# A change to a kernel

A Trainium2 kernel in Tile. Each change is traced through the code before it is run; then its result is given, and at the end why.

## The reference

~~~python
import numpy as np
def setup_inputs():
    batch, seq, d_model, r = 16, 512, 768, 16
    return {
        "x": np.random.randn(batch, seq, d_model).astype(np.float32),
        "A": np.random.randn(d_model, r).astype(np.float32) * 0.1,
        "B": np.random.randn(r, d_model).astype(np.float32) * 0.1,
        "scale": 0.5,
    }
def reference(x: np.ndarray, A: np.ndarray, B: np.ndarray, scale: float) -> np.ndarray:
    lora = np.matmul(np.matmul(x, A), B)
    return (x + scale * lora).astype(np.float32)
import numpy as _np_drawn
_drawn = setup_inputs
def setup_inputs():
    _np_drawn.random.seed(5108608)
    return _drawn()
~~~

## The kernel

This version passes the check below.

~~~python
from contextlib import ExitStack
import concourse.bass as bass
import concourse.tile as tile
from concourse import bass_utils, mybir
from concourse.bass import ds, ts
from concourse._compat import with_exitstack
MM_DT = mybir.dt.float16
PARTS = [8, 8, 16, 16, 16]
GROUP = 8
SUB = 4
APART = 4
SETS, SET = 3, 4
@with_exitstack
def kernel_body(
    ctx: ExitStack,
    tc: tile.TileContext,
    x: bass.AP,
    A: bass.AP,
    B: bass.AP,
    scale: bass.AP,
    out: bass.AP,
):
    nc = tc.nc
    fp32 = mybir.dt.float32
    P = 128
    Q = 32
    NQ = P // Q
    x2 = x.flatten_outer_dims()
    out2 = out.flatten_outer_dims()
    T, D = x2.shape
    R = A.shape[1]
    NC = D // 64
    NG = sum(PARTS) // GROUP
    PAIRS = GROUP // 2
    assert sum(PARTS) * P == T and NG * GROUP == sum(PARTS)
    sc = float(scale)
    def sb(name, shape, dtype):
        return nc.alloc_sbuf_tensor(name, shape, dtype).ap()
    def ps(name, shape):
        return nc.alloc_psum_tensor(name, shape, fp32).ap()
    ROOM = sum(PARTS[:-1])
    x_all = sb("x_sb", [P, ROOM, D], fp32)
    a_rows = sb("a_rows", [P, 64 * R], fp32)
    a_t = sb("a_t", [P, 2, R, Q], fp32)
    w_one = sb("w_one", [Q, NC, 2, R], MM_DT)
    b_rows = sb("b_rows", [P, D], fp32)
    b_half = sb("b_half", [P, D], MM_DT)
    pick = sb("pick", [P, NQ, Q], MM_DT)
    w_bd = sb("w_bd", [P, NC, 2, P], MM_DT)
    b_mm = sb("b_mm", [P, D], MM_DT)
    xn = sb("xn", [P, GROUP, D], MM_DT)
    xt = sb("xt", [P, GROUP, D], MM_DT)
    y_bd = sb("y_bd", [P, GROUP, P], MM_DT)
    lora = [ps(f"lora_ps{i}", [P, 2, D]) for i in range(2)]
    y_ps = ps("ps_yt", [P, GROUP, Q])
    sems = []
    def sem(name):
        sems.append(nc.alloc_semaphore(name))
        return sems[-1]
    parts = []
    where = []
    tok = 0
    for i, S in enumerate(PARTS):
        parts.append(tok)
        where += [(i, s) for s in range(S)]
        tok += S * P
    def memory(t2, i, s, n):
        S = PARTS[i]
        return t2[ds(parts[i], S * P), :].rearrange("(p s) d -> p s d", s=S)[:, ds(s, n), :]
    def held(i, s, n):
        return tiles(where.index((i, s)), n)
    def tiles(t, n):
        return x_all[:, ds(t % ROOM, n), :]
    LOADS = [
        (0, 0, 2), (0, 2, 6), (1, 0, 8), (2, 0, 8), (2, 8, 8), (3, 0, 16), (4, 0, 8), (4, 8, 8)
    ]
    s_load = [sem(f"s_load{k}") for k in range(len(LOADS))]
    def load_of(t):
        i, s = where[t]
        return next(k for k, ld in enumerate(LOADS) if ld[0] == i and ld[1] <= s < ld[1] + ld[2])
    assert SETS * SET == NC
    s_a, s_b = sem("s_a"), sem("s_b")
    s_ready, s_brows, s_pick = sem("s_ready"), sem("s_brows"), sem("s_pick")
    s_w, s_bh, s_bp, s_bm = sem("s_w"), sem("s_bh"), sem("s_bp"), sem("s_bm")
    s_first, s_narrow, s_turned, s_taken = sem("s_first"), sem("s_narrow"), sem("s_turned"), sem("s_taken")
    s_y, s_spread, s_lora = sem("s_y"), sem("s_spread"), sem("s_lora")
    s_free = [sem(f"s_free{p}") for p in range(PAIRS)]
    s_out0, s_out1, s_raise = sem("s_out0"), sem("s_out1"), sem("s_raise")
    s_sum, s_out = tc.alloc_semaphore("s_sum"), tc.alloc_semaphore("s_out")
    MMS = 2 * NC
    STORES = [(0, 0, 8), (1, 0, 8), (2, 0, 16), (3, 0, 16), (4, 0, 16)]
    STORED = [where.index((i, s + n - 1)) // GROUP for i, s, n in STORES]
    section = ExitStack()
    section.enter_context(tc.tile_critical(sync_engine=mybir.EngineType.Pool, no_gpsimd_drain=True))
    def on_sync(e):
        def load(k):
            ld = LOADS[k]
            e.dma_start(out=held(*ld), in_=memory(x2, *ld)).then_inc(s_load[k], 16)
        def summed(k):
            e.wait_ge(s_sum, k + 1)
            if STORED[k] + 1 < NG:
                e.sem_inc(s_free[PAIRS - 1], 1)
        def store(k, done):
            st = STORES[k]
            e.dma_start(out=memory(out2, *st), in_=held(*st)).then_inc(done, 16)
        load(0)
        load(1)
        e.wait_ge(s_ready, 1)
        blocks = A.rearrange("(c e) r -> c (e r)", e=64)
        for c in range(SETS):
            e.dma_start(
                out=a_rows[c : SET * SET : SET, :], in_=blocks[ds(c * SET, SET), :]
            ).then_inc(s_a, 16)
        e.wait_ge(s_brows, 1)
        e.dma_start(out=b_rows[0 : R * APART : APART, :], in_=B).then_inc(s_b, 16)
        for k in range(2, len(LOADS) - 2):
            load(k)
        for p in range(2, PAIRS):
            e.sem_inc(s_free[p], 1)
        summed(0)
        summed(1)
        e.wait_ge(s_lora, 2 * PAIRS + 2)
        store(0, s_out0)
        store(1, s_out1)
        e.wait_ge(s_out0, 16)
        load(len(LOADS) - 2)
        e.wait_ge(s_out1, 16)
        load(len(LOADS) - 1)
        for k in range(2, len(STORES)):
            summed(k)
            if k == 2:
                e.wait_ge(s_raise, 6)
            if k + 1 < len(STORES):
                store(k, s_out)
    here = set()
    def narrowed(e, copy, g, first, n=SUB):
        t = g * GROUP + first
        for k in dict.fromkeys(load_of(t + k) for k in range(n)):
            if (e, k) not in here:
                here.add((e, k))
                e.wait_ge(s_load[k], 16)
        if g:
            e.wait_ge(s_taken, g)
        ins = copy(out=xn[:, ds(first, n), :], in_=tiles(t, n))
        ins.then_inc(s_narrow if g else s_first if first else s_a, 1)
    def on_gpsimd(e):
        e.memset(a_rows[0:Q], 0.0).then_inc(s_ready, 1)
        e.memset(b_rows, 0.0).then_inc(s_brows, 1)
        e.memset(pick, 0.0).then_inc(s_pick, 1)
        e.memset(w_bd.rearrange("p c k m -> p (c k m)").bitcast(fp32), 0.0)
        e.memset(y_bd.rearrange("p s m -> p (s m)").bitcast(fp32), 0.0).then_inc(s_ready, 1)
        e.wait_ge(s_pick, 1)
        e.affine_select(
            out=pick, in_=pick, compare_op=mybir.AluOpType.not_equal, fill=1.0, base=0,
            pattern=[[0, NQ], [-APART, Q]], channel_multiplier=1,
        ).then_inc(s_pick, 1)
        narrowed(e, e.tensor_copy, 0, 0, SUB // 2)
        e.wait_ge(s_pick, 2)
        e.wait_ge(s_b, 16)
        e.tensor_copy(out=b_half, in_=b_rows).then_inc(s_bh, 1)
        e.wait_ge(s_ready, 3)
        e.tensor_copy(
            out=w_one.rearrange("i (c e) k r -> i c e (k r)", c=SETS),
            in_=a_t[0:Q].rearrange("i k r (e c) -> i c e (k r)", c=SET)[:, 0:SETS, 0:SET, :],
        ).then_inc(s_w, 1)
        e.wait_ge(s_w, 1)
        for b in range(NQ):
            e.tensor_copy(
                out=w_bd[ds(b * Q, Q), :, :, ds(b * Q, R)], in_=w_one
            ).then_inc(s_w, 1)
            e.wait_ge(s_w, b + 2)
        for g in range(1, NG):
            narrowed(e, e.tensor_copy, g, SUB)
    def on_scalar(e):
        narrowed(e, e.copy, 0, SUB // 2, SUB // 2)
        narrowed(e, e.copy, 0, SUB)
        e.wait_ge(s_bp, 1)
        e.copy(out=b_mm, in_=lora[0][:, 0, :]).then_inc(s_bm, 1)
        for g in range(NG):
            if g + 1 < NG:
                narrowed(e, e.copy, g + 1, 0)
            e.wait_ge(s_y, g + 1)
            for b in range(NQ):
                q = ds(b * Q, Q)
                last = e.mul(out=y_bd[q, :, q], in_=y_ps[q, :, :], mul=sc)
                if b == 0 and g + 1 < NG:
                    last.then_inc(s_narrow, 1)
            last.then_inc(s_spread, 1)
    def on_vector(e):
        e.wait_ge(s_a, SETS * 16 + 1)
        e.transpose(
            out=a_t[0:Q].rearrange("i k r c -> i (k r) c"),
            in_=a_rows[0:Q].rearrange("c (i k r) -> c (k r) i", k=2, r=R),
        ).then_inc(s_ready, 1)
        def turned(first, n):
            ts = [v[:, ds(first, n), :].bitcast(fp32) for v in (xt, xn)]
            return e.transpose(out=ts[0], in_=ts[1])
        def summed(g, p):
            xs = tiles(g * GROUP + 2 * p, 2)
            e.wait_ge(s_lora, g * PAIRS + p + 1)
            ins = e.tensor_tensor(out=xs, in0=xs, in1=lora[p % 2], op=mybir.AluOpType.add)
            if p + 1 == PAIRS and g in STORED:
                ins.then_inc(s_sum, 1)
            elif g + 1 < NG or p + 2 < PAIRS:
                ins.then_inc(s_free[p], 1)
        for h in range(2):
            e.wait_ge(s_first, h + 1)
            ins = turned(h * SUB, SUB)
        ins.then_inc(s_turned, 1)
        for g in range(NG):
            if g + 1 < NG:
                e.wait_ge(s_narrow, 3 * (g + 1))
                turned(0, GROUP).then_inc(s_turned, 1)
            for p in range(PAIRS):
                summed(g, p)
    def on_tensor(e):
        xv = xt.rearrange("p s (c j k) -> p s c j k", c=NC, k=2)
        def projected(first, last):
            for m in range(first, last):
                c, k = divmod(m, 2)
                mm = e.matmul(
                    y_ps, w_bd[:, c, k, :], xv[:, :, c, :, k],
                    start=(m == 0), stop=(m == MMS - 1),
                )
                if m == 0:
                    mm.then_inc(s_turned, -1)
                if m == 1:
                    mm.then_inc(s_taken, 1)
                if m == MMS - 1:
                    mm.then_inc(s_y, 1)
        def raised(p):
            if p == 0:
                e.wait_ge(s_spread, 1)
            free = s_free[(p + 2) % PAIRS]
            e.wait_ge(free, 1)
            t = lora[p % 2]
            mms = []
            for k in range(2):
                for n0, w in ((0, 512), (512, 256)) if k == 0 else ((0, 256), (256, 512)):
                    mms.append(e.matmul(
                        t[:, k, ds(n0, w)], y_bd[:, 2 * p + k, :], b_mm[:, ds(n0, w)],
                        start=True, stop=True,
                    ))
            if p == 0:
                mms[0].then_inc(s_raise, 1)
                mms[2].then_inc(s_spread, -1)
            mms[1].then_inc(free, -1)
            mms[-1].then_inc(s_lora, 1)
        e.wait_ge(s_pick, 2)
        e.wait_ge(s_bh, 1)
        for n0, w in ((0, 512), (512, 256)):
            last = e.matmul(
                lora[0][:, 0, ds(n0, w)], pick.rearrange("p b r -> p (b r)"),
                b_half[:, ds(n0, w)], start=True, stop=True,
            )
        last.then_inc(s_bp, 1)
        e.wait_ge(s_w, 1 + NQ)
        e.wait_ge(s_turned, 1)
        projected(0, MMS)
        e.wait_ge(s_bm, 1)
        with e.Fori(0, NG - 1):
            raised(0)
            raised(1)
            e.wait_ge(s_turned, 1)
            projected(0, MMS // 2)
            raised(2)
            raised(3)
            projected(MMS // 2, MMS)
        for p in range(PAIRS):
            raised(p)
    on_sync(nc.sync)
    on_gpsimd(nc.gpsimd)
    on_scalar(nc.scalar)
    on_vector(nc.vector)
    on_tensor(nc.tensor)
    nums = [s.num for s in sems]
    assert nums == list(range(nums[0], nums[0] + len(nums)))
    nc.gpsimd.wait_ge(s_sum, len(STORED))
    nc.gpsimd.sem_clear(range(nums[0], nums[-1] + 1))
    section.close()
    with tc.tile_critical(sync_engine=mybir.EngineType.PE, no_gpsimd_drain=True) as so_far:
        nc.tensor.wait_ge(s_out, (len(STORES) - 3) * 16)
    last = nc.sync.dma_start(out=memory(out2, *STORES[-1]), in_=held(*STORES[-1]))
    tc.add_manual_dep(
        last.ins, so_far.name,
        mybir.DependencyInfo(mybir.DependencyClass.NoSync, mybir.DependencyReason.SCHED_ONLY),
    )
_INS = ['x', 'A', 'B', 'scale']
_OUTS = [((16, 512, 768), 'float32')]
_NUMBERS = {'scale': 0.5}
def kernel(**inputs):
    import numpy as _np
    import concourse.bacc as _bacc
    import concourse.tile as _tile
    from concourse import mybir as _mybir
    from concourse.bass_utils import run_bass_kernel_spmd as _run
    nc = _bacc.Bacc("TRN2", target_bir_lowering=False, num_devices=1)
    arrays, args = {}, []
    for name in _INS:
        if name in _NUMBERS:
            args.append(_NUMBERS[name])
            continue
        a = _np.ascontiguousarray(inputs[name])
        if a.dtype.kind in "iu":
            a = a.astype(_np.int64)
        arrays[f"in_{name}_dram"] = a
        args.append(nc.dram_tensor(f"in_{name}_dram", a.shape, _mybir.dt.from_np(a.dtype), kind="ExternalInput").ap())
    for i, (shape, dtype) in enumerate(_OUTS):
        dt = _mybir.dt.from_np(_np.dtype(dtype))
        args.append(nc.dram_tensor(f"out_{i}_dram", shape, dt, kind="ExternalOutput").ap())
    with _tile.TileContext(nc) as tc:
        kernel_body(tc, *args)
    r = _run(nc, [arrays], core_ids=[0])
    got = tuple(r.results[0][f"out_{i}_dram"] for i in range(len(_OUTS)))
    return got[0]
~~~

## The check

Each version is built for the chip and then run in the instruction-level simulator with its race detector on. The run must end, and the outputs must be finite and agree with the reference within bounds. A version can fail by a data race, a semaphore race, a deadlock, NaN or inf, wrong values, a read of memory that it has not written, or a refusal by the build. The simulator fills memory that was never written with NaN and refuses most reads of bytes that still belong to an earlier tile. Tile gives a tile its slot at its first write; tiles of one tag take their slots in the order in which the code first writes them, while other ready work may be reordered; a deadlock over slots is found when the kernel is built.

## Change 1, to the kernel above

~~~diff
--- before.py
+++ after.py
@@ -51,6 +51,7 @@
     xn = sb("xn", [P, GROUP, D], MM_DT)
     xt = sb("xt", [P, GROUP, D], MM_DT)
     y_bd = sb("y_bd", [P, GROUP, P], MM_DT)
+    moved = sb("moved", [P, 2, 2, D], fp32)
     lora = [ps(f"lora_ps{i}", [P, 2, D]) for i in range(2)]
     y_ps = ps("ps_yt", [P, GROUP, Q])
     sems = []
@@ -86,6 +87,7 @@
     s_y, s_spread, s_lora = sem("s_y"), sem("s_spread"), sem("s_lora")
     s_free = [sem(f"s_free{p}") for p in range(PAIRS)]
     s_out0, s_out1, s_raise = sem("s_out0"), sem("s_out1"), sem("s_raise")
+    s_end = sem("s_end")
     s_sum, s_out = tc.alloc_semaphore("s_sum"), tc.alloc_semaphore("s_out")
     MMS = 2 * NC
     STORES = [(0, 0, 8), (1, 0, 8), (2, 0, 16), (3, 0, 16), (4, 0, 16)]
@@ -98,8 +100,6 @@
             e.dma_start(out=held(*ld), in_=memory(x2, *ld)).then_inc(s_load[k], 16)
         def summed(k):
             e.wait_ge(s_sum, k + 1)
-            if STORED[k] + 1 < NG:
-                e.sem_inc(s_free[PAIRS - 1], 1)
         def store(k, done):
             st = STORES[k]
             e.dma_start(out=memory(out2, *st), in_=held(*st)).then_inc(done, 16)
@@ -126,12 +126,13 @@
         load(len(LOADS) - 2)
         e.wait_ge(s_out1, 16)
         load(len(LOADS) - 1)
-        for k in range(2, len(STORES)):
+        for k in range(2, len(STORES) - 1):
             summed(k)
+            e.wait_ge(s_raise, STORED[k] + 2)
             if k == 2:
-                e.wait_ge(s_raise, 6)
-            if k + 1 < len(STORES):
-                store(k, s_out)
+                e.wait_ge(s_narrow, 3 * 6)
+            store(k, s_out)
+        e.sem_inc(s_end, 1)
     here = set()
     def narrowed(e, copy, g, first, n=SUB):
         t = g * GROUP + first
@@ -143,6 +144,13 @@
             e.wait_ge(s_taken, g)
         ins = copy(out=xn[:, ds(first, n), :], in_=tiles(t, n))
         ins.then_inc(s_narrow if g else s_first if first else s_a, 1)
+    LAST = PAIRS - 1
+    def added(e, g):
+        xs = tiles(g * GROUP + 2 * LAST, 2)
+        e.wait_ge(s_lora, (g + 1) * PAIRS + 2)
+        ins = e.tensor_tensor(out=xs, in0=xs, in1=moved[:, g % 2], op=mybir.AluOpType.add)
+        if g in STORED:
+            ins.then_inc(s_sum, 1)
     def on_gpsimd(e):
         e.memset(a_rows[0:Q], 0.0).then_inc(s_ready, 1)
         e.memset(b_rows, 0.0).then_inc(s_brows, 1)
@@ -171,6 +179,9 @@
             e.wait_ge(s_w, b + 2)
         for g in range(1, NG):
             narrowed(e, e.tensor_copy, g, SUB)
+            if g > 1:
+                added(e, g - 2)
+        added(e, NG - 2)
     def on_scalar(e):
         narrowed(e, e.copy, 0, SUB // 2, SUB // 2)
         narrowed(e, e.copy, 0, SUB)
@@ -179,13 +190,18 @@
         for g in range(NG):
             if g + 1 < NG:
                 narrowed(e, e.copy, g + 1, 0)
-            e.wait_ge(s_y, g + 1)
+            if g:
+                e.wait_ge(s_lora, g * PAIRS)
+            else:
+                e.wait_ge(s_y, 1)
             for b in range(NQ):
                 q = ds(b * Q, Q)
                 last = e.mul(out=y_bd[q, :, q], in_=y_ps[q, :, :], mul=sc)
                 if b == 0 and g + 1 < NG:
                     last.then_inc(s_narrow, 1)
             last.then_inc(s_spread, 1)
+            if g:
+                e.copy(out=moved[:, (g - 1) % 2], in_=lora[LAST % 2]).then_inc(s_free[LAST], 1)
     def on_vector(e):
         e.wait_ge(s_a, SETS * 16 + 1)
         e.transpose(
@@ -199,8 +215,8 @@
             xs = tiles(g * GROUP + 2 * p, 2)
             e.wait_ge(s_lora, g * PAIRS + p + 1)
             ins = e.tensor_tensor(out=xs, in0=xs, in1=lora[p % 2], op=mybir.AluOpType.add)
-            if p + 1 == PAIRS and g in STORED:
-                ins.then_inc(s_sum, 1)
+            if p == LAST:
+                ins.then_inc(s_end, 1)
             elif g + 1 < NG or p + 2 < PAIRS:
                 ins.then_inc(s_free[p], 1)
         for h in range(2):
@@ -211,7 +227,7 @@
             if g + 1 < NG:
                 e.wait_ge(s_narrow, 3 * (g + 1))
                 turned(0, GROUP).then_inc(s_turned, 1)
-            for p in range(PAIRS):
+            for p in range(PAIRS if g + 1 == NG else LAST):
                 summed(g, p)
     def on_tensor(e):
         xv = xt.rearrange("p s (c j k) -> p s c j k", c=NC, k=2)
@@ -262,10 +278,9 @@
             raised(0)
             raised(1)
             e.wait_ge(s_turned, 1)
-            projected(0, MMS // 2)
+            projected(0, MMS)
             raised(2)
             raised(3)
-            projected(MMS // 2, MMS)
         for p in range(PAIRS):
             raised(p)
     on_sync(nc.sync)
@@ -275,7 +290,8 @@
     on_tensor(nc.tensor)
     nums = [s.num for s in sems]
     assert nums == list(range(nums[0], nums[0] + len(nums)))
-    nc.gpsimd.wait_ge(s_sum, len(STORED))
+    nc.gpsimd.wait_ge(s_sum, len(STORED) - 1)
+    nc.gpsimd.wait_ge(s_end, 2)
     nc.gpsimd.sem_clear(range(nums[0], nums[-1] + 1))
     section.close()
     with tc.tile_critical(sync_engine=mybir.EngineType.PE, no_gpsimd_drain=True) as so_far:
~~~

### Trace

1. Hunks in order.
- New SBUF tensor `moved` [128, 2, 2, 768] fp32.
- New semaphore `s_end`.
- Sync's `summed` no longer raises `s_free[3]`.
- Sync's tail stores k = 2, 3 after `s_sum`, `s_raise`, and for k = 2 `s_narrow >= 18`; then `s_end` +1.
- New `added(e, g)`: GpSimd adds `moved[:, g % 2]` into tiles 8g+6, 8g+7 of `x_all` and, for g in `STORED`, raises `s_sum`.
- GpSimd calls `added` for g = 0..5 in its loop, then 6.
- Scalar waits on `s_lora >= 4g` in place of `s_y` for g > 0, copies `lora[1]` into `moved`, raises `s_free[3]`.
- Vector sums pair 3 only in group 7, raising `s_end`.
- PE runs `projected(0, MMS)` whole, between `raised(1)` and `raised(2)`.
- The final wait is `s_sum >= 4` and `s_end >= 2`.

2. Constants. NG = 8, PAIRS = 4, LAST = 3, ROOM = 48, STORED = [0, 1, 3, 5, 7]. Raise (g, p) brings `s_lora` to 4g+p+1. Trip g of PE is R(g,0), R(g,1), projection of g+1, R(g,2), R(g,3).

3. Space and operands. Bytes per partition before: x_all 147456, a_rows 4096, a_t 4096, w_one 768, b_rows 3072, b_half 1536, pick 256, w_bd 6144, b_mm 1536, xn 12288, xt 12288, y_bd 2048, total 195584. With `moved` at 12288 it is 207872. The Trainium skill, SBUF — State Buffer, gives about 208 KiB usable, which leaves about 5,000 bytes. `added` touches only SBUF; the PSUM read of `lora[1]` is on Scalar. Both are legal.

4. `y_ps` and `y_bd`. Scalar for g ≥ 1 waits `s_lora >= 4g`, raised by the last matmul of R(g-1,3), which follows projection g. The Trainium skill, TensorE: Matmul & The Clock Gate, states that matmuls start and end in program order, so `y_ps` is complete and all reads of `y_bd` for g-1 are finished. Projection g+1 overwrites `y_ps` after R(g,0), which waits `s_spread >= 1`, raised by the last mul.

5. `s_free[3]` and `lora[1]`. `raised(1)` waits on `s_free[(1+2)%4]` = `s_free[3]`. Sync's initial +1 serves R(0,1). Scalar's copy in trip g (1..7) reads `lora[1]` holding R(g-1,3), after the wait `s_lora >= 4g`, and its increment frees R(g,1). That is 8 increments for 8 waits. Each increment follows the previous decrement, since mms[1] of R(g-1,1) precedes count 4g. R(g,3) waits `s_free[1]`, raised by Vector's sum (g,1). Banks: `lora[0]` and `lora[1]` are 6144 bytes each, three banks apiece. Scalar reads `lora[1]` while PE writes `lora[0]` and Vector reads `lora[0]`; Vector's next read of `lora[1]` needs R(g,1), which follows the copy.

6. `moved`, read after write. `added(g)` waits `s_lora >= 4g+6`, the end of R(g+1,1). That raise waited on `s_free[3]` from the copy in Scalar trip g+1, which wrote `moved[:, g % 2]`. For g = 6 the wait is 30 ≤ 32, met by R(7,1).

7. `moved`, write after read. Can the copy in trip g+3, into slot (g+2)%2, overtake `added(g)`? It waits `s_lora >= 4(g+3)`, which follows projection g+3, then `s_turned`, then Vector's `s_narrow >= 3(g+3)`. GpSimd's order is narrowed(g+2), added(g), narrowed(g+3). Does count 3(g+3) contain narrowed(g+3) of GpSimd? Increments for g+4 cannot fill it: the narrows for g+4 wait `s_taken >= g+4`, and Scalar's mul in trip g+3 waits on projection g+3, both behind that turn. So GpSimd's narrowed(g+3) has completed. The Trainium skill, GPSIMD Engine Reference, warns that cores are not synchronised across instructions, but each core works through its own 16 partitions in order, and completion needs all eight. So `added(g)` has read its slot. With g = 0: `added(0)`, narrowed(3), `s_narrow` = 9, copy in trip 3 into slot 0. With g = 4: narrowed(7), count 21, copy in trip 7. This order rests on the GpSimd queue, not on an increment of `added`.

8. Deadlock. `added(g-2)` needs R(g-1,1), which needs Scalar trip g-1. That trip begins with narrowed(g), needing `s_taken >= g`, given by projection g-1, which is earlier. On PE, GpSimd's narrowed(g+1) is first needed for projection g+1, after R(g,1). Vector's order is turned(g+1), sums (g,0..2): R(g,2) needs sum (g,0), which follows turned(g+1), which needs the mul of trip g; all are available. Loads 6 and 7 follow stores 0 and 1, which need `s_sum >= 2` (`added(1)`, after narrowed(3) and R(2,1)) and `s_lora >= 10`. No load of group 6 or 7 is needed for these. No cycle forms.

9. Stores 0 and 1. `s_sum >= 2` covers pair 3 of groups 0 and 1. Vector's sums (1,1) and (1,2): R(1,3) waited on (1,1), and R(2,0) waited `s_free[2]` from (1,2); both precede `s_lora >= 10`, and (1,0) precedes R(1,2). Narrow reads of groups 0 and 1 precede their projections. Loads 6 and 7 wait `s_out0`, `s_out1`.

10. Store 2, groups 2 and 3. `s_sum` comes only from GpSimd: added(0), (1), (3), (5) give 1..4. Count 3 is `added(3)`; `added(2)` has no increment and precedes it on GpSimd, and narrowed(5) also follows it. `s_raise >= 5` is mms[0] of R(4,0), which waited on sum (3,2); earlier raises waited on (3,0) and (3,1). `s_narrow >= 18` is reachable through group 6 narrows, since loads 6 and 7 were issued earlier; Vector waits on the same value 18.

11. Store 3, groups 4 and 5. `s_sum >= 4` is `added(5)`; `s_raise >= 7` is R(6,0), after sum (5,2). `added(4)` precedes narrowed(7) and `added(5)` on GpSimd.

12. End. Group 7: `s_free[0]` and `s_free[1]` rise at p = 0, 1; p = 2 raises nothing; p = 3 waits `s_lora >= 32` and raises `s_end`. Sync's +1 makes 2. The clear therefore follows all of Sync's waits, PE's last matmul and Vector's last wait. Scalar's last wait (28) precedes its copy, which R(7,1) consumed. `s_out` receives 32 from stores 2 and 3, matching `(5-3)*16`. `added(6)` has no increment; the last store reads its tiles after `section.close()`. The closing code of the section is not printed. GpSimd's own `wait_ge` and `sem_clear` come after it in the queue. `s_y` rises to 8 with one wait at 1; the second increment follows R(0,0), which follows that wait through `s_spread`.

13. Values. Every pair of every group is added once: pairs 0..2 by Vector, pair 3 by GpSimd for groups 0..6 and by Vector for group 7, all in fp32.

14. Forecast. No certain fault is found. The riskiest new accesses are the overwrite of `moved`, closed by `e.wait_ge(s_narrow, 3 * (g + 1))` through GpSimd's queue order, and the last store's read of tiles written by `added(6)`, whose order depends on the unprinted section exit with `no_gpsimd_drain=True`. A data race there is possible but not shown by the printed lines. A pass is expected.

Verdict before the run: it passes the check (chance of passing: 62 in 100).

### Result

The version failed with a data race.

~~~text
RaceCondition: Single-core race (core 0)
READ(x_sb) without proper synchronization with prior op WRITE(x_sb) which is Pool instruction #32, but this READ is only synchronized with Pool instructions through #31. The current op is SDMA packets on HWDGE queue of SP (qSPDynamicHW) engines 0,1,2,3,4,5,6,7,8,9,10,11,12,13,14,15 (#16 on engine 0).
Prior Instruction I-146 :  PL TensorTensor wait:S[s_lora]>=30 out=[dt.float32@x_sb_set+4608:[[36864, 128], [1, 1536]]] in=[dt.float32@x_sb_set+4608:[[36864, 128], [1, 1536]], dt.float32@moved_set:[[3072, 128], [1, 1536]]] op=AluOpType.add 
Current Instruction I-400 :  SP DMACopy wait:S[Pool_sequencer_49]>=3 out=[dt.float32@out_0_dram_set+4718592:[[12288, 128], [1, 12288]]] in=[dt.float32@x_sb_set:[[36864, 128], [1, 12288]]] queue=qSPDynamicHW mode=Copy oob_is_err=True cce_op=AluOpType.bypass single_packet=False ant_dge_precooked=True  update:S[DMAHW0_49]+=16
~~~

## Trying a fix

Steps 12 and 14 name this exposure. Pool instruction #32, I-146 with `s_lora` >= 30, is `added(6)`; I-400 is the last store. The closing waits cover Pool only through #31. `added(6)` must raise `s_end`, and the closing wait must count it.

~~~diff
--- before.py
+++ after.py
@@ -152,4 +152,6 @@
         if g in STORED:
             ins.then_inc(s_sum, 1)
+        elif g + 2 == NG:
+            ins.then_inc(s_end, 1)
     def on_gpsimd(e):
         e.memset(a_rows[0:Q], 0.0).then_inc(s_ready, 1)
@@ -292,5 +294,5 @@
     assert nums == list(range(nums[0], nums[0] + len(nums)))
     nc.gpsimd.wait_ge(s_sum, len(STORED) - 1)
-    nc.gpsimd.wait_ge(s_end, 2)
+    nc.gpsimd.wait_ge(s_end, 3)
     nc.gpsimd.sem_clear(range(nums[0], nums[-1] + 1))
     section.close()
~~~

`s_end` now receives exactly three increments, from Sync, Vector's last sum and `added(6)`, so the wait for 3 cannot pass before that write completes, and the clear and last store follow it. The other unsignalled adds, for groups 0, 2 and 4, precede a signalled Pool add before their stores. No space or new semaphore is needed. The remaining risk is a second fault hidden by the first; it looks small. Chance of passing: 91 in 100.

The patched version passed the check.

The pass confirms that the reported read is now ordered after `added(6)`; the patched version was not run on a chip. The patch cures the fault: the closing wait now ends only when all three `s_end` increments have come. It keeps the whole change and gives up only the clear and exit running ahead of that add. Raising `s_sum` there and awaiting a fifth count would be another place. The argument before the run misnamed one add: `STORED` holds group 0, so `added(0)` raises `s_sum` itself, and the other unsignalled adds are only those for groups 2 and 4.

## Why change 1 failed

A wait proves only the increments that it counts, and a wait or clear that is merely queued behind an add does not prove that the add has completed. The Trainium skill, PSUM — Partial Sum Buffer, gives the rule: the sequencer waits for dispatch, not completion. In the original kernel Vector did every add, and its last one raised the fifth `s_sum` that GpSimd awaited.

On a chip the store could read those tiles before the add lands, though timing may hide it (not run).

The trace in hindsight. Step 12 reached the spot and left it open: "GpSimd's own `wait_ge` and `sem_clear` come after it in the queue." Queue position is no cover. Step 14 then called the race "possible but not shown by the printed lines" and forecast a pass, which would hold only if the section exit waited for GpSimd's engine.

The printed code pointed to the fault. By its name `no_gpsimd_drain=True` waives that drain. Step 10 had already listed the `s_sum` increments as groups 0, 1, 3, 5, so the wait for 4 ends at `added(5)`. Unlike `added(2)` and `added(4)`, `added(6)` is the last compute instruction of `on_gpsimd`, so no later GpSimd increment covers it. The overwrite of `moved`, the other risk that step 14 named, is untouched by the patch, and the patched version passes with it.

To carry over. When writes move to GpSimd inside a section opened with `no_gpsimd_drain=True`, check that the last such write, or a GpSimd compute instruction or an explicit drain after it, carries an increment and that a wait counts it before a later DMA reads those bytes. A clear, or a wait that counts no such increment, placed behind the write in the queue does not by itself show completion.
